# A change to a kernel

A Trainium2 kernel in Tile for eight cores. Each change is traced through the code before it is run; then its result is given, and at the end why.

## The reference

~~~python
import jax, jax.numpy as jnp
from jax import lax
import numpy as np
D_MODEL = 1024
BATCH = 1
SEQ = 512
DEPTH = 2
N_A = DEPTH // 2
N_B = DEPTH - N_A
N_DENSE = (DEPTH + 1) // 2
N_MOE = DEPTH // 2
POOL_WINDOWS = (2, 4, 8, 16)
N_POOL_GROUPS = len(POOL_WINDOWS)
GW = D_MODEL // N_POOL_GROUPS
HEAD_DIM = 64
N_HEADS = D_MODEL // HEAD_DIM
Q_BLOCK = 128
D_FF = 2816
N_EXPERTS = 8
TOP_K = 2
D_FF_EXPERT = 3584
EXPERT_BLOCK = 128
RMS_EPS = 1e-6
kernel_name = "yoco_pool_stickbreak_moe_trunk"
def rmsnorm(x, g):
    xf = x.astype(jnp.float32)
    inv = lax.rsqrt(jnp.mean(xf * xf, axis=-1, keepdims=True) + RMS_EPS)
    return (xf * inv).astype(x.dtype) * g
def multiscale_pool(h, w_groups, scale):
    B, S, D = h.shape
    hf = h.astype(jnp.float32)
    cs = jnp.cumsum(hf, axis=1)
    t = jnp.arange(S)
    pooled = []
    for gi, w in enumerate(POOL_WINDOWS):
        sl = slice(gi * GW, (gi + 1) * GW)
        csg = cs[..., sl]
        lagged = jnp.pad(csg, ((0, 0), (w, 0), (0, 0)))[:, :S]
        count = jnp.minimum(t + 1, w).astype(jnp.float32)[None, :, None]
        pooled.append((csg - lagged) / count - hf[..., sl])
    p = jnp.stack(pooled, axis=2).astype(h.dtype)
    y = jnp.einsum('bsgc,gcd->bsgd', p, w_groups).reshape(B, S, D)
    return y * scale
def stick_breaking_attention(q, k, v):
    S = q.shape[2]
    scale = HEAD_DIM ** -0.5
    outs = []
    for i in range(S // Q_BLOCK):
        L = (i + 1) * Q_BLOCK
        qb = q[:, :, i * Q_BLOCK:L]
        kb = k[:, :, :L]
        vb = v[:, :, :L]
        z = jnp.einsum('bhqd,bhkd->bhqk', qb, kb).astype(jnp.float32) * scale
        qpos = i * Q_BLOCK + jnp.arange(Q_BLOCK)
        kpos = jnp.arange(L)
        causal = kpos[None, :] < qpos[:, None]
        log_beta = jax.nn.log_sigmoid(z)
        log_keep = jnp.where(causal, log_beta - z, 0.0)
        log_after = lax.cumsum(log_keep, axis=3, reverse=True) - log_keep
        a = jnp.where(causal, jnp.exp(log_beta + log_after), 0.0)
        outs.append(jnp.einsum('bhqk,bhkd->bhqd', a.astype(vb.dtype), vb))
    return jnp.concatenate(outs, axis=2)
def split_heads(t):
    B, S, _ = t.shape
    return t.reshape(B, S, N_HEADS, HEAD_DIM).transpose(0, 2, 1, 3)
def merge_heads(t):
    B, H, S, Dh = t.shape
    return t.transpose(0, 2, 1, 3).reshape(B, S, H * Dh)
def swiglu(h, w_in, w_out):
    g, u = jnp.split(h @ w_in, 2, axis=-1)
    return (jax.nn.silu(g) * u) @ w_out
def moe_swiglu(h, w_router, w_in, w_out):
    B, S, D = h.shape
    N = B * S
    NK = N * TOP_K
    hf = h.reshape(N, D)
    logits = hf.astype(jnp.float32) @ w_router.astype(jnp.float32)
    top_v, top_e = lax.top_k(logits, TOP_K)
    gates = jax.nn.softmax(top_v, axis=-1)
    flat_e = top_e.reshape(NK).astype(jnp.int32)
    flat_g = gates.reshape(NK).astype(h.dtype)
    flat_tok = jnp.arange(NK, dtype=jnp.int32) // TOP_K
    order = jnp.argsort(flat_e)
    sorted_e = flat_e[order]
    counts = jnp.bincount(flat_e, length=N_EXPERTS).astype(jnp.int32)
    padded = (counts + EXPERT_BLOCK - 1) // EXPERT_BLOCK * EXPERT_BLOCK
    pend = jnp.cumsum(padded)
    pstart = pend - padded
    cstart = jnp.cumsum(counts) - counts
    dest = pstart[sorted_e] + jnp.arange(NK, dtype=jnp.int32) - cstart[sorted_e]
    cap = NK + N_EXPERTS * EXPERT_BLOCK
    n_blk = cap // EXPERT_BLOCK
    tok_buf = jnp.zeros((cap,), jnp.int32).at[dest].set(flat_tok[order])
    gate_buf = jnp.zeros((cap,), h.dtype).at[dest].set(flat_g[order])
    blk_start = jnp.arange(n_blk, dtype=jnp.int32) * EXPERT_BLOCK
    blk_e = jnp.minimum(jnp.searchsorted(pend, blk_start, side='right'), N_EXPERTS - 1)
    xs = hf[tok_buf].reshape(n_blk, EXPERT_BLOCK, D)
    def expert_block(args):
        xb, e = args
        g, u = jnp.split(xb @ w_in[e], 2, axis=-1)
        return (jax.nn.silu(g) * u) @ w_out[e]
    ys = lax.map(expert_block, (xs, blk_e)).reshape(cap, D)
    y = jnp.zeros_like(hf).at[tok_buf].add(ys * gate_buf[:, None])
    return y.reshape(B, S, D)
def setup_float32(seed: int = 0) -> dict:
    key = jax.random.key(0)
    ks = jax.random.split(key, 16)
    f32 = jnp.float32
    def nrm(k, shape, fan_in):
        return jax.random.normal(k, shape, f32) * (fan_in ** -0.5)
    def gain(k, shape):
        return 1.0 + 0.02 * jax.random.normal(k, shape, f32)
    return {
        "x": jax.random.normal(ks[0], (BATCH, SEQ, D_MODEL), f32),
        "g_mix": gain(ks[1], (DEPTH, D_MODEL)),
        "g_ffn": gain(ks[2], (DEPTH, D_MODEL)),
        "pool_w": nrm(ks[3], (N_A, N_POOL_GROUPS, GW, GW), GW),
        "pool_scale": gain(ks[4], (N_A, D_MODEL)),
        "g_kv": gain(ks[5], (D_MODEL,)),
        "w_kv": nrm(ks[6], (D_MODEL, 2 * D_MODEL), D_MODEL),
        "w_q": nrm(ks[7], (N_B, D_MODEL, D_MODEL), D_MODEL),
        "w_o": nrm(ks[8], (N_B, D_MODEL, D_MODEL), D_MODEL),
        "ffn_in": nrm(ks[9], (N_DENSE, D_MODEL, 2 * D_FF), D_MODEL),
        "ffn_out": nrm(ks[10], (N_DENSE, D_FF, D_MODEL), D_FF),
        "w_router": nrm(ks[11], (N_MOE, D_MODEL, N_EXPERTS), D_MODEL),
        "moe_in": nrm(ks[12], (N_MOE, N_EXPERTS, D_MODEL, 2 * D_FF_EXPERT), D_MODEL),
        "moe_out": nrm(ks[13], (N_MOE, N_EXPERTS, D_FF_EXPERT, D_MODEL), D_FF_EXPERT),
        "g_final": gain(ks[14], (D_MODEL,)),
    }
def reference_float32(x, g_mix, g_ffn, pool_w, pool_scale, g_kv, w_kv, w_q, w_o,
              ffn_in, ffn_out, w_router, moe_in, moe_out, g_final):
    k_sh = None
    v_sh = None
    for l in range(DEPTH):
        h = rmsnorm(x, g_mix[l])
        if l < N_A:
            x = x + multiscale_pool(h, pool_w[l], pool_scale[l])
        else:
            b = l - N_A
            q = split_heads(h @ w_q[b])
            o = stick_breaking_attention(q, k_sh, v_sh)
            x = x + merge_heads(o) @ w_o[b]
        h = rmsnorm(x, g_ffn[l])
        if l % 2 == 0:
            x = x + swiglu(h, ffn_in[l // 2], ffn_out[l // 2])
        else:
            x = x + moe_swiglu(h, w_router[l // 2], moe_in[l // 2], moe_out[l // 2])
        if l == N_A - 1:
            kv = rmsnorm(x, g_kv) @ w_kv
            k_part, v_part = jnp.split(kv, 2, axis=-1)
            k_sh = split_heads(k_part)
            v_sh = split_heads(v_part)
    return rmsnorm(x, g_final)
_drawn_inputs = setup_float32
def setup_float32(seed=0):
    import zlib
    import numpy as np
    out = dict(_drawn_inputs(seed))
    spreads = {}
    factors = {'g_kv': 3.289, 'g_final': 2.86}
    for name, (base, spread) in spreads.items():
        noise = np.random.default_rng([zlib.crc32(name.encode()), seed]).standard_normal(out[name].shape)
        drawn = base * np.exp(spread * noise) if base else spread * noise
        out[name] = __import__('jax').numpy.asarray(drawn.astype(out[name].dtype))
    for name, factor in factors.items():
        out[name] = (out[name] * factor).astype(out[name].dtype)
    return out
def setup_inputs():
    return {k: jnp.asarray(v).astype(jnp.bfloat16) for k, v in setup_float32(0).items()}
def reference(**inputs):
    out = reference_float32(**{k: v.astype(jnp.float32) for k, v in inputs.items()})
    return jax.tree.map(lambda v: v.astype(jnp.bfloat16), out)
~~~

## The kernel

This version passes the check below. Parts that the changes do not touch are left out, as marked.

~~~python
import numpy as np
import ml_dtypes
from concourse import mybir
import concourse.bass as bass
G8 = [list(range(8))]
ALL = ("core_a", "core_b", "hbm")
BF = mybir.dt.bfloat16
F32 = mybir.dt.float32
HF = mybir.dt.float16
AF = mybir.ActivationFunctionType
OP = mybir.AluOpType
D, S, NT = 1024, 512, 160
WIN = (2, 4, 8, 16)
EPS = 1e-6
def input_shard_spec():
    return {
        "w_q": (None, None, ALL),
        "ffn_out": (None, ALL, None),
        "moe_in": (None, ALL, None, None),
        "moe_out": (None, ALL, None, None),
    }
def _consts():
# ... lines 23 to 35 left out
    ident = np.eye(128, dtype=np.float32)
# ... lines 37 to 43 left out
    iota = np.tile(np.arange(NT, dtype=np.float32), (128, 1))
# ... lines 45 to 47 left out
def kernel(tc, ins, outs):
    nc = tc.nc
    pe, dve, act, sp, gp = nc.tensor, nc.vector, nc.scalar, nc.sync, nc.gpsimd
# ... lines 51 to 56 left out
    pers = tc.alloc_tile_pool(name="pers", bufs=1)
    big = tc.alloc_tile_pool(name="big", bufs=1)
    FB = 11 * 8192
    def pt(shape, dt, name):
        return pers.tile(shape, dt, name=name)
    def bt(shape, dt, name, off):
        return big.tile(shape, dt, name=name, offset=off)
    def ft(shape, dt, name, off):
        return big.tile(shape, dt, name=name, offset=FB + off)
    def after(dma, instr):
        tc.add_manual_dep(dma.ins, instr.ins.name, mybir.DependencyInfo(mybir.DependencyClass.Sync, mybir.DependencyReason.DATA), reason="pace")
    def order(later, earlier):
        tc.add_manual_dep(later.ins, earlier.ins.name, mybir.DependencyInfo(mybir.DependencyClass.NoSync, mybir.DependencyReason.SCHED_ONLY), reason="order")
# ... lines 70 to 72 left out
    ident, ones, esel = c1[:, 0:128], c1[:, 128:256], c1[0:96, 256:320]
# ... lines 74 to 85 left out
    gfbc = pt([128, 512], BF, "gfbc")
    wr = pt([128, 8, 8], BF, "wr")
    gw = pt([128, 8, 8], BF, "gw")
    x3f = pt([128, 8, 64], F32, "x3f")
# ... lines 90 to 102 left out
    def gload(k):
        o = vecr[8 * k:8 * k + 8, :] if k < 2 else vecs[8 * k - 16:8 * k - 8, :]
        return (gp if k < 2 else sp).dma_start(out=o, in_=gv[k].rearrange("(c p) -> c p", p=128))
    pw = ft([128, 4, 2, 256], BF, "pw", 16384)
    psbc = ft([128, 4, 256], BF, "psbc", 24576)
    sp.dma_start(out=xo[16:48], in_=x[0, bass.ds(pid * 32, 32), :])
    act.dma_start(out=xo[48:96], in_=x[0, bass.ds(pid * 32 + 240, 48), :])
    sp.dma_start(out=xo[0:16], in_=x[0, bass.ds((pid * 32 + 496) % 512, 16), :])
# ... lines 111 to 120 left out
    sp.dma_start(out=pw[:], in_=ins["pool_w"][0].rearrange("g (c p) o -> p g c o", p=128))
# ... lines 122 to 127 left out
    sp.dma_start(out=wfi[:, :, 0:352], in_=fin[:, :, bass.ds(pid * 352, 352)])
# ... lines 129 to 142 left out
        for hh in range(2):
# ... lines 144 to 148 left out
    psA = tc.alloc_tile_pool(name="psA", bufs=1, space=bass.MemoryType.PSUM)
    nps = [0]
    def ps(name, tag, bufs, shape=(128, 512)):
        nps[0] += 1
        return psA.tile(list(shape), F32, name="%s_%d" % (name, nps[0]), tag=tag, bufs=bufs)
    wm = pt([128, 128], BF, "wm")
    dve.memset(wm[:], 0.0)
    def warm(p, n, prev=None):
        for i in range(n):
            m = pe.matmul(p, lhsT=wm[:], rhs=wm[:].unsqueeze(1).broadcast_to([128, 4, 128]), start=True, stop=True)
            if prev is not None:
                order(m, prev)
                prev = None
        return m
    def gains(lo, src, n, first=None):
        p = ps("pv", "mm", 4)
        m = pe.matmul(p[:, 0:n], lhsT=src[:], rhs=ident[0:n, 0:n], start=True, stop=True)
        if first is not None:
            order(m, first)
        return dve.tensor_copy(vec[:, lo:lo + n], p[:, 0:n])
    pws = ft([128, 4, 2, 256], HF, "pws", 20480)
    def rsqrt_mean(dst, src, eng=dve):
        eng.tensor_scalar(dst, src, EPS, None, op0=OP.add)
        return gp.tensor_tensor(dst, dst, mhalf[0:dst.shape[0], 0:dst.shape[1]], op=OP.pow)
# ... lines 173 to 181 left out
    def ag_x1(h):
        ag(7 + h, x1T[h][:].rearrange("p r c t -> p r (c t)"), x1s[:, h].rearrange("p c t -> p (c t)"))
    def mixer():
# ... lines 185 to 188 left out
        for k in range(2):
# ... lines 190 to 193 left out
            order(act.copy(psbc[:, 2 * k:2 * k + 2].rearrange("p g o -> p (g o)"), p[:]), er)
        dve.reciprocal(ssx[0:96], ssx[0:96])
        eh = dve.tensor_scalar(ht[:], xo[:], ssx[0:96], None, op0=OP.mult)
        order(gains(0, vecr, 16, m), eh)
        p = pb
        warm(p[:].rearrange("p c t -> p (c t)"), 3, m)
        for c in range(8):
            m = pe.matmul(p[:, c], lhsT=ht[:, 128 * c:128 * c + 128], rhs=bandp[:, c // 2], start=True, stop=True)
        ep = dve.tensor_mul(pT[:], p[:], vec[:, 0:8].unsqueeze(2).broadcast_to([128, 8, 64]))
        for g in range(4):
            order((gp if g == 3 else dve).tensor_mul(pws[:, g], pw[:, g], psbc[:, g].unsqueeze(1).broadcast_to([128, 2, 256])), eh if g != 2 else ep)
        p = ps("px1", "mm", 4, (128, 8, 64))
        warm(p[:].rearrange("p c t -> p (c t)"), 3, m)
        for c in range(8):
            g, k = c // 2, c % 2
            pe.matmul(p[:, c], lhsT=xo[:, 128 * c:128 * c + 128], rhs=esel, start=True, stop=False)
            for ci in range(2):
                m = pe.matmul(p[:, c], lhsT=pws[:, g, ci, 128 * k:128 * k + 128], rhs=pT[:, 2 * g + ci], start=False, stop=(ci == 1))
        pv = p[:].rearrange("p c (h t) -> p c h t", h=2)
        for h in range(2):
            ex = dve.tensor_mul(x1s[:, h], pv[:, :, h], vec[:, 8:16].unsqueeze(2).broadcast_to([128, 8, 32]))
            if h == 0:
                ag_x1(0)
                wfu.append(sp.dma_start(out=wfi[:, :, 352:704], in_=fin[:, :, bass.ds(pid * 352 + 2816, 352)]))
                after(wfu[0], ex)
        act.activation(sq1[:], p[:], AF.Square)
        act.copy(x1f[:].rearrange("p c h t -> p (c h t)"), p[:].rearrange("p c t -> p (c t)"))
        trig = cc.last_trigger
# ... lines 222 to 226 left out
    def send_inv1(m):
        m, e = norm_b(0, 64, m)
        ag(9, inv1[:].rearrange("p r h t -> p r (h t)"), isd[0][:])
        ag_x1(1)
        late_loads(e)
        return m
    def norm_a(k, sq, n):
        p = ps("nc", "z1", 1)
        for c in range(8):
            pe.matmul(p[0:n, 0:1], lhsT=sq[:, c], rhs=ones[:, 0:1], start=(c == 0), stop=(c == 7))
        if k == 0:
            pw_ = act.activation(icol[0:n, 0:1], p[0:n, 0:1], AF.Sqrt, bias=eps[0:n])
            dve.reciprocal(icol[0:n, 0:1], icol[0:n, 0:1])
        else:
            pw_ = rsqrt_mean(icol[0:n, k:k + 1], p[0:n, 0:1])
        dve.tensor_scalar(dg[k][0:n, 0:n], ident[0:n, 0:n], icol[0:n, k:k + 1], None, op0=OP.mult)
        return pw_
    def norm_b(k, n, first=None):
        p = ps("nb", "z1", 1)
        m = pe.matmul(p[:, 0:n], lhsT=ones32[0:n], rhs=dg[k][0:n, 0:n], start=True, stop=True)
        if first is not None:
            order(m, first)
        return m, dve.tensor_copy(isd[k][:, 0:n], p[:, 0:n])
    at = [ft([128, 3, 256], BF, "at%d" % h, 70656 + 1536 * h) for h in range(2)]
    snd = [ft([128, 8, 8, 32], BF, "snd0", 45056), ft([128, 8, 8, 32], BF, "snd1", 38912)]
    def ffn_in(h, hook, first):
        pgs = [ps("pg", "mm", 4) for _ in range(3)]
        sgs, ev = [], []
        for k in range(2):
            for f in range(3):
                M = 128 if f < 2 else 96
# ... lines 258 to 266 left out
                if k == 0:
# ... lines 268 to 271 left out
                    sgs.append((sg, dve.tensor_mul(sg[0:M], sg[0:M], iv)))
                else:
                    ev.append(dve.tensor_mul(at[h][0:M, f].rearrange("p (r t) -> p r t", r=8), pv, sgs[f][0][0:M]))
        return ev, m
    def ffn_out(h, first=None, hook=None):
        for q in range(4):
# ... lines 278 to 280 left out
            for k in range(2):
                c = 2 * q + k
                for f in range(3):
                    M = 128 if f < 2 else 96
# ... lines 285 to 290 left out
            if q % 2:
                r = act.copy(o, i)
            else:
                r = dve.tensor_copy(o, i)
        return m, r
    cc_outs = [rs[0][:], rs[1][:], x2T[0][:], x2T[1][:], oall[0][:], hall[0][:], gall[:], x1T[0][:], x1T[1][:], inv1[:], inv2[0][:], inv2[1][:], hall[1][:], oall[1][:]]
    with tc.collective(replica_groups=G8, shared_outs=cc_outs, sems=14) as cc:
        sem = cc.sems
        def a2a(k, dst, src):
            inc = cc.remote_dma_broadcast_einops(dst, src, remote_sem=sem[k], rearrange="R p S f -> S p R f")
            cc.wait_inc(sem[k], inc, acquire=[dst])
        def ag(k, dst, src, pat="R p f -> S p R f"):
            inc = cc.remote_dma_broadcast_einops(dst, src, remote_sem=sem[k], repeat=pat)
            cc.wait_inc(sem[k], inc, acquire=[dst])
        m = mixer()
        W1IN = ins["moe_in"][0, 0].rearrange("(c p) f -> p c f", p=128)
        W2IN = ins["moe_out"][0, 0].rearrange("(j c p) d -> j p c d", p=128, c=4)
        def woff(k):
            if k < 11:
                return 8192 * k
            if k < 16:
                return FB + 8192 * (k - 11)
            return 8192 * (k - 16)
        def wload(k, tagn=""):
            if k < 14:
                i, u = k // 2, k % 2
                t = bt([128, 8, 512], BF, "w%d%s" % (k, tagn), woff(k))
                d = [sp.dma_start(out=t[:, 4 * a:4 * a + 4], in_=W1IN[:, 4 * a:4 * a + 4, 3584 * u + 512 * i:3584 * u + 512 * i + 512]) for a in range(2)] if k in HALF else [sp.dma_start(out=t[:], in_=W1IN[:, :, 3584 * u + 512 * i:3584 * u + 512 * i + 512])]
            else:
                t = bt([128, 4, 1024], BF, "w%d%s" % (k, tagn), woff(k))
                d = [sp.dma_start(out=t[:], in_=W2IN[k - 14])]
            return t, d
        wt = {}
        HALF = (4, 5)
        def load(ks, ev, ev2=None):
            for k in ks:
                wt[k], ds = wload(k)
                for a, d in enumerate(ds):
                    after(d, ev2 if a and ev2 is not None else ev)
        sq2 = [ft([128, 8, 32], BF, "sq2%d" % h, 14336 + 512 * h) for h in range(2)]
        def send_inv2(h, first):
            m, e = norm_b(1 + h, 32, first)
            ag(10 + h, inv2[h][:], isd[1 + h][:, 0:32])
            return m, e
        def sum_x2(h, first=None, nw=3):
            p = ps("sx", "z0" if h == 0 else "mm", 1 if h == 0 else 4)
            if first is not None and nw:
                first = warm(p[:], nw, first)
            for r in range(8):
                m = pe.matmul(p[:, 0:256], lhsT=ident, rhs=rs[h][:, r], start=(r == 0), stop=(r == 7))
                if r == 0 and first is not None:
                    order(m, first)
            pv = p[:, 0:256].rearrange("p (c t) -> p c t", c=8)
            e = dve.tensor_add(x2b[h][:], pv, x1f[:, :, h])
            ag(2 + h, x2T[h][:], x2b[h][:].rearrange("p c t -> p (c t)"))
            act.activation(sq2[h][:], x2b[h][:], AF.Square)
            order(dve.tensor_add(x2f[:, :, h], pv, x1f[:, :, h]), e)
            return m, e
        def hook0(f, k, m, ev):
            return send_inv1(m) if (f, k) == (0, 0) else None
        def fold(k, e):
            gk = [vec[:, 16:24], vec[:, 24:32], vec[:, 24:32]]
            e2 = dve.tensor_mul(wqs[:, k], wqr[:, k], gk[k].unsqueeze(2).broadcast_to([128, 8, 128]))
            order(e2, e)
            return e2
        def gains2(m):
            gains(16, vecs, 24, m)
            return None
# ... lines 359 to 362 left out
        def hook1(f, k, m, ev):
            if (f, k) == (1, 1):
                m, e = sum_x2(0, m, 0)
                load(range(1, 2), e)
                order(dve.tensor_mul(gw[:], wr[:], vec[:, 32:40].unsqueeze(2).broadcast_to([128, 8, 8])), e)
                return m
            if (f, k) == (2, 1):
                norm_a(1, sq2[0], 32)
                return None
# ... lines 372 to 380 left out
        vt = [ft([128, 2, 128], HF, "vt%d" % h, 26624 + 512 * h) for h in range(2)]
        spt = [ft([128, 2, 2 + 2 * h, 256], HF, "sp%d" % h, 27648 + 2048 * h) for h in range(2)]
        aT = [ft([128, 2, 2 + 2 * h, 256], HF, "aT%d" % h, 45056 + 2048 * h) for h in range(2)]
        os_ = [pt([128, 8, 32], BF, "os%d" % h) for h in range(2)]
        def qk_mm(h, pqk, k, prev):
            xh = x2T[h][:].rearrange("p r (c t) -> p r c t", c=8)
            for c in range(8):
                m = pe.matmul(pqk[:, 256 * k:256 * k + 256], lhsT=wqs[:, k, c], rhs=xh[:, :, c], start=(c == 0), stop=(c == 7))
                if c == 0:
                    order(m, prev)
            return m
        def qk_out(h, pqk):
            iv = inv2[h][:].rearrange("p r t -> p (r t)")
            dve.scalar_tensor_tensor(qT[h][:], pqk[:, 0:256], 0.125, iv, op0=OP.mult, op1=OP.mult)
            dve.tensor_mul(kT[h][:], pqk[:, 256:512], iv)
        def values(h, prev):
# ... lines 397 to 406 left out
            for t in range(2):
                mb = pe.matmul(pvt[:, 128 * t:128 * t + 128], lhsT=vT[:, 128 * t:128 * t + 128], rhs=ident, start=True, stop=True)
            act.copy(vt[h][:].rearrange("p t d -> p (t d)"), pvt[:, 0:256])
            return m
        def zmm(pz, h, hd, j, last, prev=None):
            nb = 2 + 2 * h
            b = 64 * hd
            kk = kT[j // 2][b:b + 64, 128 * (j % 2):128 * (j % 2) + 128]
            lo = 128 if j == nb - 1 else 0
            diag = j >= nb - 2
            m = pe.matmul(pz[:, j, lo:256], lhsT=kk, rhs=qT[h][b:b + 64, lo:256], start=True, stop=(last and not diag))
            if prev is not None:
                order(m, prev)
            if diag:
                m = pe.matmul(pz[:, j, lo:lo + 128], lhsT=ident, rhs=maskn, start=False, stop=last)
            return m
        def attn_a(h, prev):
            nb = 2 + 2 * h
            for hd in range(2):
                pz = ps("pz%d" % hd, "z%d" % hd, 1, (128, nb, 256))
                if h:
                    for i in range(2):
                        warm(pz[:, 2 * i:2 * i + 2].rearrange("p j t -> p (j t)"), 1, m if hd else prev)
                for j in range(nb):
                    m = zmm(pz, h, hd, j, True, prev if j == 0 else None)
                act.activation(spt[h][:, hd, 0:nb - 1], pz[:, 0:nb - 1], AF.Softplus)
                act.activation(spt[h][:, hd, nb - 1, 128:256], pz[:, nb - 1, 128:256], AF.Softplus)
            return m
        def attn_b(h, prev=None, mid=None):
            nb = 2 + 2 * h
            for hd in range(2):
                pz = ps("pc%d" % hd, "z%d" % hd, 1, (128, nb, 256))
                for j in range(nb):
                    lo = 128 if j == nb - 1 else 0
                    zmm(pz, h, hd, j, False, prev if j == 0 else None)
                    m = pe.matmul(pz[:, j, lo:256], lhsT=negT, rhs=spt[h][:, hd, j, lo:256], start=False, stop=(j == nb - 1))
                    for jj in range(j + 1, nb):
                        lo2 = 128 if jj == nb - 1 else 0
                        m = pe.matmul(pz[:, j, lo2:256], lhsT=negO, rhs=spt[h][:, hd, jj, lo2:256], start=False, stop=(jj == nb - 1))
                prev = m if mid is None or hd else mid(m)
                act.activation(aT[h][:, hd, 0:nb - 1], pz[:, 0:nb - 1], AF.Exp)
                act.activation(aT[h][:, hd, nb - 1, 128:256], pz[:, nb - 1, 128:256], AF.Exp)
            return m
        def attn_c(h, prev):
            nb = 2 + 2 * h
            po = ps("pav", "mm", 4)
            for hd in range(2):
                b = 64 * hd
                for j in range(nb):
                    lo = 128 if j == nb - 1 else 0
                    m = pe.matmul(po[b:b + 64, lo:256], lhsT=vt[j // 2][:, j % 2, b:b + 64], rhs=aT[h][:, hd, j, lo:256], start=(j == 0), stop=(j == nb - 1))
                    if j == 0:
                        order(m, prev)
            return m, dve.tensor_copy(os_[h][:], po[:, 0:256].rearrange("p (r t) -> p r t", r=8))
# ... lines 461 to 477 left out
        a2a(4, oall[0][:], os_[0][:])
        after(sp.dma_start(out=wo[:], in_=ins["w_o"][0].rearrange("(c p) d -> p c d", p=128)), e)
        load(range(4, 5), ei, e)
        w5 = e
# ... lines 482 to 492 left out
        for h in range(2):
            for c in range(8):
                lo = 64 * (c % 4) + 32 * h
                for r in range(8):
                    m = pe.matmul(px[c // 4][:, lo:lo + 32], lhsT=wo[:, r, 128 * c:128 * c + 128], rhs=oall[h][:, r], start=(r == 0), stop=(r == 7))
                    if r == 0:
                        order(m, mx)
# ... lines 500 to 505 left out
        dve.tensor_add(xa, px[0][:, 0:256], fa)
        act.activation(sa, xa, AF.Square)
        dve.tensor_add(xb, px[1][:, 0:256], fb)
        act.activation(sb, xb, AF.Square)
        px3t = ps("px3t", "mm", 4)
        warm(px3t[:], 3, mx)
        for c in range(8):
            hh, cl = c // 4, c % 4
            m = pe.matmul(px3t[64 * hh:64 * hh + 64, 128 * cl:128 * cl + 128], lhsT=x3T[:, c], rhs=ident, start=True, stop=True)
        plog = ps("plog", "mm", 4)
        for hh in range(2):
            for c in range(8):
                mm = pe.matmul(plog[64 * hh:64 * hh + 64, 0:8], lhsT=x3T[:, c], rhs=gw[:, c], start=(c == 0), stop=(c == 7))
                if c + hh == 0:
                    order(mm, m)
            for c in range(8):
                mm = pe.matmul(plog[64 * hh:64 * hh + 64, 8:9], lhsT=sq3[:, c], rhs=ones[:, 0:1], start=(c == 0), stop=(c == 7))
        pwm = ps("pwm", "z0", 1)
        warm(pwm[:], 11, mm)
# ... lines 525 to 533 left out
        ga = pt([128, 4, 8], F32, "ga")
        e = dve.tensor_scalar(gs[:, 8:9], plog[:, 8:9], EPS, None, op0=OP.add)
        order(e, eh)
        order(gp.tensor_tensor(gs[:, 8:9], gs[:, 8:9], mhalf[:, 0:1], op=OP.pow), trig)
        order(dve.max(v8[:], plog[:, 0:8]), e)
        dve.max_index(i8[:], v8[:], plog[:, 0:8])
        dve.tensor_scalar(gt[:, 0:1], v8[:, 0:1], v8[:, 1:2], 0.5, op0=OP.subtract, op1=OP.mult)
        dve.tensor_copy(i8f[:], i8[:])
        act.activation(gt[:, 1:2], gt[:, 0:1], AF.Tanh, scale=gs[:, 8:9])
        for k in range(2):
            dve.tensor_scalar(ga[:, k], iota[:, 0:8], i8f[:, k:k + 1], 0.5, op0=OP.is_equal, op1=OP.mult)
        dve.tensor_add(ga[:, 2], ga[:, 0], ga[:, 1])
        dve.tensor_sub(ga[:, 3], ga[:, 0], ga[:, 1])
        e = dve.scalar_tensor_tensor(gs[:, 0:8], ga[:, 3], gt[:, 1:2], ga[:, 2], op0=OP.mult, op1=OP.add)
        order(dve.tensor_mul(hs[:, 256:512], px3t[:, 256:512], g1bc[:, 256:512]), e)
        for i in range(2):
            order(dve.tensor_add(x3f[:, 4 * i:4 * i + 4].rearrange("p c t -> p (c t)"), px[i][:, 0:256], (fa, fb)[i]), e)
        ag(6, gall[:], gs[:])
        ag(12, hall[1][:], hs[:, 256:512])
        load(range(7, 16), e)
    psA.release()
    psB = tc.alloc_tile_pool(name="psB", bufs=1, space=bass.MemoryType.PSUM)
    def ps2(name, tag, bufs, shape=(128, 512)):
        nps[0] += 1
        return psB.tile(list(shape), F32, name="%s_%d" % (name, nps[0]), tag=tag, bufs=bufs)
# ... lines 559 to 562 left out
    gme = gall[:, :, bass.ds(pid, 1)].rearrange("p r a -> p (r a)")
    e = dve.tensor_scalar(sel[:], gme, 0.0, None, op0=OP.is_gt)
    dve.memset(scum[:, 0:1], 0.0)
    dve.tensor_tensor_scan(scum[:, 1:9], sel[:], sel[:], 0.0, op0=OP.add, op1=OP.bypass)
    order(dve.tensor_copy(ge[:], gme), e)
    ppos = ps2("ppos", "f", 1)
    pe.matmul(ppos[:, 0:8], lhsT=bdT, rhs=sel[:], start=True, stop=False)
    pe.matmul(ppos[:, 0:8], lhsT=bd1, rhs=scum[:, 0:8], start=False, stop=True)
    pcnt = ps2("pcnt", "f", 1)
    pe.matmul(pcnt[:, 0:1], lhsT=bd1, rhs=scum[:, 8:9], start=True, stop=True)
    cnt = pt([128, 1], mybir.dt.int32, "cnt")
    off = pt([128, 8], F32, "off")
    dve.tensor_scalar(off[:], sel[:], -1e4, 1e4, op0=OP.mult, op1=OP.add)
    dve.tensor_add(pos[:], ppos[:, 0:8], off[:])
    P = ft([128, 8, NT], HF, "P", 40960)
    PGT = ft([128, 2, 512], BF, "PGT", 43520)
    Xe = ft([128, 8, NT], HF, "Xe", 45568)
    acts = ft([128, 28, NT], BF, "acts", 48128)
    PG = ft([64, 8, NT], BF, "PG", 71936)
    for r in range(8):
        ep = (gp if r == 7 else dve).tensor_scalar(P[:, r], iota, pos[:, r:r + 1], gall[:, r, 8:9], op0=OP.is_equal, op1=OP.mult)
        if r == 6:
            order(dve.tensor_scalar(cnt[:], pcnt[:, 0:1], float(NT), None, op0=OP.is_gt), ep)
    pxs = [ps2("pxe%d" % b, "yt"[b // 2], 2, (128, NT)) for b in range(4)]
    for r in range(8):
        for i in range(2):
            for hh in range(2):
                pe.matmul(pxs[2 * i + hh][:], lhsT=hall[0][64 * hh:64 * hh + 64, r, 128 * i:128 * i + 128], rhs=P[64 * hh:64 * hh + 64, r], start=(r == 0), stop=(r == 7))
    for i in range(2):
        dve.tensor_copy(Xe[:, i], pxs[2 * i][:])
        act.copy(Xe[:, 4 + i], pxs[2 * i + 1][:])
    pxs = [ps2("pxf%d" % hh, "gu", 3, (128, 2, NT)) for hh in range(2)]
    for i in range(2):
        for r in range(8):
            for hh in range(2):
                pe.matmul(pxs[hh][:, i], lhsT=hall[1][64 * hh:64 * hh + 64, r, 128 * i:128 * i + 128], rhs=P[64 * hh:64 * hh + 64, r], start=(r == 0), stop=(r == 7))
    dve.tensor_copy(Xe[:, 2:4], pxs[0][:])
    act.copy(Xe[:, 6:8], pxs[1][:])
    def combine(e):
        for r in range(8):
            order(dve.tensor_scalar(PG[:, r], iota[0:64], pos[0:64, r:r + 1], ge[0:64, r:r + 1], op0=OP.is_equal, op1=OP.mult), e)
    def combine_t(prev):
        pgt = [ps2("pgt", "t", 2) for _ in range(2)]
        for r in range(8):
            m = pe.matmul(pgt[0][:, 64 * r:64 * r + 64], lhsT=PG[:, r, 0:128], rhs=ident[0:64, 0:64], start=True, stop=True)
            order(m, prev)
            prev = m
        for r in range(8):
            for q in range(4):
                m = pe.matmul(pgt[1][32 * q:32 * q + 32, 64 * r:64 * r + 64], lhsT=PG[:, r, 128:160], rhs=ident[0:64, 0:64], start=True, stop=True)
                order(m, prev)
                prev = m
        act.copy(PGT[:, 0], pgt[0][:])
        act.copy(PGT[:, 1], pgt[1][:])
        return prev
    for i in range(7):
        for k in (2 * i, 2 * i + 1):
            if k not in wt:
                wt[k], d = wload(k)
        for s in range(4):
            f = 4 * i + s
            if f == 4:
                combine(ea)
            if f == 20:
                loads, (rv,) = nc.values_load_multi_w_load_instructions(cnt[0:1, 0:1], min_val=0, max_val=1)
            nxt = combine_t(mg) if f == 12 else None
            pg = ps2("pgu", "gu", 3, (128, 2, NT))
            for u in range(2):
                for c in range(8):
                    mg = pe.matmul(pg[:, u], lhsT=wt[2 * i + u][:, c, 128 * s:128 * s + 128], rhs=Xe[:, c], start=(c == 0), stop=(c == 7))
                    if nxt is not None:
                        order(mg, nxt)
                        nxt = None
            sg = ft([128, NT], F32, "sgm%d" % f, 74496 + 640 * (f % 3))
            act.activation(sg[:], pg[:, 0], AF.Silu)
            ea = dve.tensor_mul(acts[:, f], sg[:], pg[:, 1])
    for k in range(16, 21):
        wt[k], d = wload(k)
    yacc = bt([128, 8, 512], BF, "yacc", 8192 * 9)
    dve.memset(yacc[:], 0.0)
    SEGS = ((0, 4), (4, 2), (6, 1), (7, 1))
    last = [None]
    def seq(m, end=None):
        if last[0] is not None:
            order(m, last[0])
        last[0] = end or m
        return m
    def main_rows(k):
        c0, n = SEGS[k]
        N, d0 = 128 * n, 128 * c0
        pm = ps2("pm", "y", 2)
        fs = [*range(14), *range(24, 28), *range(14, 24)] if k == 0 else list(range(28))
        for f in fs:
            m = pe.matmul(pm[:, 0:N], lhsT=acts[:, f, 0:128], rhs=wt[14 + f // 4][:, f % 4, d0:d0 + N], start=(f == 0), stop=(f == fs[-1]))
            if k > 1 or (k == 0 and f == 24):
                seq(m)
            if k == 0 and f in (13, 27):
                last[0] = m
            if k == 0 and f == 14:
                seq(m)
                last[0] = None
        return pm, m
    pm0, m = main_rows(0)
    for ld in loads:
        if ld.ins.engine == mybir.EngineType.SP:
            order(ld, m)
    tc.mark_branch_hint_location("more", rv, mybir.ALL_ENGINES)
    N2 = S - NT
    CUT = ((0, NT), (NT, NT), (2 * NT, N2 - 2 * NT))
    KT = ((0, 128), (128, 128), (256, N2 - 256))
    with tc.If(rv > 0, label="more"):
        P2 = bt([128, 8, N2], HF, "P2", 40960)
        Xe2 = bt([128, 8, N2], HF, "Xe2", 46592)
        PG2 = bt([64, 8, N2], BF, "PG2", 52224)
        PGT2 = bt([128, 3, 512], BF, "PGT2", 57856)
        acts2 = ft([128, 28, N2], BF, "acts2", 0)
        pos2 = pt([128, 8], F32, "pos2")
        for i, (c0, n) in enumerate(CUT):
            dve.tensor_scalar(pos2[:], pos[:], -float(NT * (i + 1)), None, op0=OP.add)
            for r in range(8):
                dve.tensor_scalar(P2[:, r, c0:c0 + n], iota[:, 0:n], pos2[:, r:r + 1], gall[:, r, 8:9], op0=OP.is_equal, op1=OP.mult)
                dve.tensor_scalar(PG2[:, r, c0:c0 + n], iota[0:64, 0:n], pos2[0:64, r:r + 1], ge[0:64, r:r + 1], op0=OP.is_equal, op1=OP.mult)
        for c in range(8):
            b, cl = 64 * (c // 4), c % 4
            p = ps2("px2", "gu", 3)
            for r in range(8):
                pe.matmul(p[:, 0:N2], lhsT=hall[cl // 2][b:b + 64, r, 128 * (cl % 2):128 * (cl % 2) + 128], rhs=P2[b:b + 64, r], start=(r == 0), stop=(r == 7))
            dve.tensor_copy(Xe2[:, c], p[:, 0:N2])
        for k, (k0, kn) in enumerate(KT):
            p = ps2("pgt2", "t", 2)
            for r in range(8):
                pe.matmul(p[0:kn, 64 * r:64 * r + 64], lhsT=PG2[:, r, k0:k0 + kn], rhs=ident[0:64, 0:64], start=True, stop=True)
            act.copy(PGT2[0:kn, k], p[0:kn])
        for f in range(28):
            wf = bt([128, 2, 8, 128], BF, "wf%d" % f, 62464 + 4096 * (f % 2))
            for u in range(2):
                sp.dma_start(out=wf[:, u], in_=W1IN[:, :, 3584 * u + 128 * f:3584 * u + 128 * f + 128])
            pg = [ps2("pg2", "gu", 3) for _ in range(2)]
            for u in range(2):
                for c in range(8):
                    pe.matmul(pg[u][:, 0:N2], lhsT=wf[:, u, c], rhs=Xe2[:, c], start=(c == 0), stop=(c == 7))
            sg = bt([128, N2], F32, "sg2%d" % f, 70656)
            act.activation(sg[:], pg[0][:, 0:N2], AF.Silu)
            dve.tensor_mul(acts2[:, f], sg[:], pg[1][:, 0:N2])
        ys2 = bt([128, 3, 1024], BF, "ys2", 40960)
        for d in range(2):
            for k, (k0, kn) in enumerate(KT):
                p = ps2("py2", "gu", 3)
                for f in range(28):
                    pe.matmul(p[0:kn], lhsT=acts2[:, f, k0:k0 + kn], rhs=wt[14 + f // 4][:, f % 4, 512 * d:512 * d + 512], start=(f == 0), stop=(f == 27))
                act.copy(ys2[0:kn, k, 512 * d:512 * d + 512], p[0:kn])
        for c in range(8):
            p = ps2("ps2c", "t", 2)
            for k, (k0, kn) in enumerate(KT):
                pe.matmul(p[:], lhsT=ys2[0:kn, k, 128 * c:128 * c + 128], rhs=PGT2[0:kn, k], start=(k == 0), stop=(k == 2))
            dve.tensor_copy(yacc[:, c], p[:])
    ysc, land = [], []
    for k, (c0, n) in enumerate(SEGS):
        ysc.append(ft([128, 8, n, 64], BF, "ysc%d" % k, 63744 + 1024 * c0))
        land.append(bt([128, 8, n, 64], BF, "land%d" % k, 8192 * 10 + 1024 * c0))
    outf = [bt([128, 8, 256], BF, "outf%d" % k, 8192 * 5 + 4096 * k) for k in range(2)]
    with tc.collective(replica_groups=G8, shared_outs=[t[:] for t in land + outf], sems=6) as cc2:
        xf = ft([128, 8, 64], BF, "xf", 76416)
        jf = ft([128, 8, 64], BF, "jf", 40960)
        inf_ = pt([128, 1], F32, "inf")
        fs = pt([128, 512], BF, "fs")
        pss = ps2("pss", "f", 1)
        def combine_seg(k):
            c0, n = SEGS[k]
            pf = ps2("pf", "gu", 3)
            for r in range(8):
                seq(pe.matmul(pf[:, 0:64 * n], lhsT=ident, rhs=land[k][:, r].rearrange("p c t -> p (c t)"), start=(r == 0), stop=(r == 7)))
            xk = xf[:, c0:c0 + n].rearrange("p c t -> p (c t)")
            dve.tensor_add(xk, pf[:, 0:64 * n], x3f[:, c0:c0 + n].rearrange("p c t -> p (c t)"))
            act.activation(jf[:, c0:c0 + n].rearrange("p c t -> p (c t)"), xk, AF.Square)
        def token_major(cs):
            for c in cs:
                hh, cl = c // 4, c % 4
                seq(pe.matmul(pxo[64 * hh:64 * hh + 64, 128 * cl:128 * cl + 128], lhsT=xf[:, c], rhs=ident, start=True, stop=True))
        def scatter(k):
            c0, n = SEGS[k]
            if k == 3:
                pq = [ps2("psq", "gu", 3), ps2("psq", "y", 2)]
                for a in range(2):
                    seq(pe.matmul(pq[a][:, 0:256], lhsT=ident, rhs=yacc[:, 7, 256 * a:256 * a + 256], start=True, stop=False))
                for a in range(2):
                    ts = slice(256 * a, 256 * a + 256)
                    for u in range(2):
                        seq(pe.matmul(pq[a][:, 0:256], lhsT=ysl[k][:, u], rhs=PGT[:, u, ts], start=False, stop=(u == 1)))
                    o = ysc[k][:, 4 * a:4 * a + 4, 0]
                    i = pq[a][:, 0:256].rearrange("p (r t) -> p r t", r=4)
                    if a:
                        act.copy(o, i)
                    else:
                        dve.tensor_copy(o, i)
            for i in range(n if k < 3 else 0):
                psc = ps2("psc", "gu", 3)
                for u in range(2):
                    m = pe.matmul(psc[:], lhsT=ysl[k][:, u, 128 * i:128 * i + 128], rhs=PGT[:, u], start=(u == 0), stop=(u == 1))
                    if k > 1:
                        seq(m)
                dve.tensor_add(ysc[k][:, :, i], psc[:].rearrange("p (r t) -> p r t", r=8), yacc[:, c0 + i].rearrange("p (r t) -> p r t", r=8))
            inc = cc2.remote_dma_broadcast_einops(land[k][:].rearrange("p r c t -> p r (c t)"), ysc[k][:].rearrange("p r c t -> p r (c t)"), remote_sem=cc2.sems[k], rearrange="R p S f -> S p R f")
            cc2.wait_inc(cc2.sems[k], inc, acquire=[land[k][:]])
        ysl = []
        for k, (c0, n) in enumerate(SEGS):
            N, d0 = 128 * n, 128 * c0
            pr = ps2("pr", "t", 2)
            for f in range(28):
                q = 32 * (f % 4)
                m = pe.matmul(pr[q:q + 32, 0:N], lhsT=acts[:, f, 128:160], rhs=wt[14 + f // 4][:, f % 4, d0:d0 + N], start=(f < 4), stop=(f >= 24))
                if k > 1:
                    seq(m)
            if k > 0:
                scatter(k - 1)
            if k > 1:
                combine_seg(k - 2)
            pm = pm0 if k == 0 else main_rows(k)[0]
            ysl.append(ft([128, 2, N], BF, "ysl%d" % k, 57088 + 512 * c0))
            dve.tensor_copy(ysl[k][:, 1], pr[:, 0:N])
            ey = act.copy(ysl[k][:, 0], pm[:, 0:N])
            if k == 0:
                order(act.activation(dum[:], eps[:], AF.Sqrt), ey)
        pxo = ps2("pxo", "t", 2)
        token_major(range(6))
        scatter(3)
        combine_seg(2)
        token_major((6,))
        combine_seg(3)
        token_major((7,))
        for hh in range(2):
            for c in range(8):
                pe.matmul(pss[64 * hh:64 * hh + 64, 0:1], lhsT=jf[:, c], rhs=ones[:, 0:1], start=(c == 0), stop=(c == 7))
        act.activation(inf_[:], pss[:, 0:1], AF.Sqrt, bias=eps[:])
        dve.reciprocal(inf_[:], inf_[:])
        ov = out[0].rearrange("(b r t) d -> b t r d", b=2, t=32)
        for k in range(2):
            cs = slice(256 * k, 256 * k + 256)
            dve.scalar_tensor_tensor(fs[:, cs], pxo[:, cs], inf_[:, 0:1], gfbc[:, cs], op0=OP.mult, op1=OP.mult)
            inc = cc2.remote_dma_broadcast_einops(outf[k][:], fs[:, cs], remote_sem=cc2.sems[4 + k], repeat="R p f -> S p R f")
            cc2.wait_inc(cc2.sems[4 + k], inc, acquire=[outf[k][:]])
    for k in range(2):
        for hh in range(2):
            for b in range(2):
                (sp if b else act).dma_start(out=ov[b][:, :, 512 * hh + 256 * k:512 * hh + 256 * k + 256], in_=outf[k][64 * hh + 32 * b:64 * hh + 32 * b + 32])
    psB.release()
    big.release()
    pers.release()
~~~

## The check

Each version is built for the chip and then run in the instruction-level simulator with its race detector on. The run must end, and the outputs must be finite and agree with the reference within bounds. A version can fail by a data race, a semaphore race, a deadlock, NaN or inf, wrong values, a read of memory that it has not written, or a refusal by the build. The simulator fills memory that was never written with NaN and refuses most reads of bytes that still belong to an earlier tile. Tile gives a tile its slot at its first write; tiles of one tag take their slots in the order in which the code first writes them, while other ready work may be reordered; a deadlock over slots is found when the kernel is built.

## Change 1, to the kernel above

~~~diff
--- before.py
+++ after.py
@@ -641,6 +641,11 @@
     yacc = bt([128, 8, 512], BF, "yacc", 8192 * 9)
     dve.memset(yacc[:], 0.0)
     SEGS = ((0, 4), (4, 2), (6, 1), (7, 1))
+    CH = (0, 1, 4, 5, 2, 6, 3, 7)
+    def seg(t, k):
+        n = t.shape[1] // 8
+        v = t.rearrange("p (h c) -> p h c", h=2) if len(t.shape) == 2 else t.rearrange("p (h c) t -> p h c t", h=2)
+        return v[:, :, 0:2 * n] if k == 0 else v[:, :, 2 * n:3 * n] if k == 1 else v[:, k - 2:k - 1, 3 * n:4 * n]
     last = [None]
     def seq(m, end=None):
         if last[0] is not None:
@@ -649,11 +654,11 @@
         return m
     def main_rows(k):
         c0, n = SEGS[k]
-        N, d0 = 128 * n, 128 * c0
+        N = 128 * n
         pm = ps2("pm", "y", 2)
         fs = [*range(14), *range(24, 28), *range(14, 24)] if k == 0 else list(range(28))
         for f in fs:
-            m = pe.matmul(pm[:, 0:N], lhsT=acts[:, f, 0:128], rhs=wt[14 + f // 4][:, f % 4, d0:d0 + N], start=(f == 0), stop=(f == fs[-1]))
+            m = pe.matmul(pm[:, 0:N].rearrange("p (h d) -> p h d", h=2 if k < 2 else 1), lhsT=acts[:, f, 0:128], rhs=seg(wt[14 + f // 4][:, f % 4], k), start=(f == 0), stop=(f == fs[-1]))
             if k > 1 or (k == 0 and f == 24):
                 seq(m)
             if k == 0 and f in (13, 27):
@@ -720,31 +725,40 @@
     for k, (c0, n) in enumerate(SEGS):
         ysc.append(ft([128, 8, n, 64], BF, "ysc%d" % k, 63744 + 1024 * c0))
         land.append(bt([128, 8, n, 64], BF, "land%d" % k, 8192 * 10 + 1024 * c0))
-    outf = [bt([128, 8, 256], BF, "outf%d" % k, 8192 * 5 + 4096 * k) for k in range(2)]
-    with tc.collective(replica_groups=G8, shared_outs=[t[:] for t in land + outf], sems=6) as cc2:
+    outf = bt([128, 8, 514], BF, "outf", 8192 * 5)
+    res = bt([128, 8, 512], BF, "res", 8192 * 7)
+    with tc.collective(replica_groups=G8, shared_outs=[t[:] for t in land + [outf]], sems=7) as cc2:
         xf = ft([128, 8, 64], BF, "xf", 76416)
         jf = ft([128, 8, 64], BF, "jf", 40960)
         inf_ = pt([128, 1], F32, "inf")
-        fs = pt([128, 512], BF, "fs")
+        fs = pt([128, 514], BF, "fs")
         pss = ps2("pss", "f", 1)
+        def early(i, lo, hi, ks):
+            p = ps2("pxe", "gu", 3)
+            token_major(p, ks)
+            dve.tensor_mul(fs[:, lo:hi], p[:, lo:hi], gfbc[:, lo:hi])
+            gather(i, fs[:, lo:hi], lo, hi)
         def combine_seg(k):
             c0, n = SEGS[k]
             pf = ps2("pf", "gu", 3)
             for r in range(8):
                 seq(pe.matmul(pf[:, 0:64 * n], lhsT=ident, rhs=land[k][:, r].rearrange("p c t -> p (c t)"), start=(r == 0), stop=(r == 7)))
-            xk = xf[:, c0:c0 + n].rearrange("p c t -> p (c t)")
-            dve.tensor_add(xk, pf[:, 0:64 * n], x3f[:, c0:c0 + n].rearrange("p c t -> p (c t)"))
-            act.activation(jf[:, c0:c0 + n].rearrange("p c t -> p (c t)"), xk, AF.Square)
-        def token_major(cs):
-            for c in cs:
-                hh, cl = c // 4, c % 4
-                seq(pe.matmul(pxo[64 * hh:64 * hh + 64, 128 * cl:128 * cl + 128], lhsT=xf[:, c], rhs=ident, start=True, stop=True))
+            hv = {"h": 2 if k < 2 else 1}
+            dve.tensor_add(xf[:, c0:c0 + n].rearrange("p (h c) t -> p h c t", **hv), pf[:, 0:64 * n].rearrange("p (h c t) -> p h c t", t=64, **hv), seg(x3f[:], k))
+            act.activation(jf[:, c0:c0 + n].rearrange("p c t -> p (c t)"), xf[:, c0:c0 + n].rearrange("p c t -> p (c t)"), AF.Square)
+        def token_major(p, ks):
+            for i in ks:
+                hh, cl = CH[i] // 4, CH[i] % 4
+                seq(pe.matmul(p[64 * hh:64 * hh + 64, 128 * cl:128 * cl + 128], lhsT=xf[:, i], rhs=ident, start=True, stop=True))
+        def gather(i, src, lo, hi):
+            inc = cc2.remote_dma_broadcast_einops(outf[:, :, lo:hi], src, remote_sem=cc2.sems[4 + i], repeat="R p f -> S p R f")
+            cc2.wait_inc(cc2.sems[4 + i], inc, acquire=[outf[:, :, lo:hi]])
         def scatter(k):
             c0, n = SEGS[k]
             if k == 3:
                 pq = [ps2("psq", "gu", 3), ps2("psq", "y", 2)]
                 for a in range(2):
-                    seq(pe.matmul(pq[a][:, 0:256], lhsT=ident, rhs=yacc[:, 7, 256 * a:256 * a + 256], start=True, stop=False))
+                    seq(pe.matmul(pq[a][:, 0:256], lhsT=ident, rhs=yacc[:, CH[7], 256 * a:256 * a + 256], start=True, stop=False))
                 for a in range(2):
                     ts = slice(256 * a, 256 * a + 256)
                     for u in range(2):
@@ -761,16 +775,18 @@
                     m = pe.matmul(psc[:], lhsT=ysl[k][:, u, 128 * i:128 * i + 128], rhs=PGT[:, u], start=(u == 0), stop=(u == 1))
                     if k > 1:
                         seq(m)
-                dve.tensor_add(ysc[k][:, :, i], psc[:].rearrange("p (r t) -> p r t", r=8), yacc[:, c0 + i].rearrange("p (r t) -> p r t", r=8))
+                dve.tensor_add(ysc[k][:, :, i], psc[:].rearrange("p (r t) -> p r t", r=8), yacc[:, CH[c0 + i]].rearrange("p (r t) -> p r t", r=8))
             inc = cc2.remote_dma_broadcast_einops(land[k][:].rearrange("p r c t -> p r (c t)"), ysc[k][:].rearrange("p r c t -> p r (c t)"), remote_sem=cc2.sems[k], rearrange="R p S f -> S p R f")
             cc2.wait_inc(cc2.sems[k], inc, acquire=[land[k][:]])
         ysl = []
         for k, (c0, n) in enumerate(SEGS):
-            N, d0 = 128 * n, 128 * c0
+            N = 128 * n
+            if k == 3:
+                early(0, 0, 256, range(4))
             pr = ps2("pr", "t", 2)
             for f in range(28):
                 q = 32 * (f % 4)
-                m = pe.matmul(pr[q:q + 32, 0:N], lhsT=acts[:, f, 128:160], rhs=wt[14 + f // 4][:, f % 4, d0:d0 + N], start=(f < 4), stop=(f >= 24))
+                m = pe.matmul(pr[q:q + 32, 0:N].rearrange("p (h d) -> p h d", h=2 if k < 2 else 1), lhsT=acts[:, f, 128:160], rhs=seg(wt[14 + f // 4][:, f % 4], k), start=(f < 4), stop=(f >= 24))
                 if k > 1:
                     seq(m)
             if k > 0:
@@ -783,28 +799,28 @@
             ey = act.copy(ysl[k][:, 0], pm[:, 0:N])
             if k == 0:
                 order(act.activation(dum[:], eps[:], AF.Sqrt), ey)
-        pxo = ps2("pxo", "t", 2)
-        token_major(range(6))
+        early(1, 256, 384, (4, 5))
         scatter(3)
         combine_seg(2)
-        token_major((6,))
+        pxo = ps2("pxo", "t", 2)
+        token_major(pxo, (6,))
         combine_seg(3)
-        token_major((7,))
+        token_major(pxo, (7,))
+        dve.tensor_mul(fs[:, 384:512], pxo[:, 384:512], gfbc[:, 384:512])
         for hh in range(2):
             for c in range(8):
                 pe.matmul(pss[64 * hh:64 * hh + 64, 0:1], lhsT=jf[:, c], rhs=ones[:, 0:1], start=(c == 0), stop=(c == 7))
         act.activation(inf_[:], pss[:, 0:1], AF.Sqrt, bias=eps[:])
-        dve.reciprocal(inf_[:], inf_[:])
-        ov = out[0].rearrange("(b r t) d -> b t r d", b=2, t=32)
-        for k in range(2):
-            cs = slice(256 * k, 256 * k + 256)
-            dve.scalar_tensor_tensor(fs[:, cs], pxo[:, cs], inf_[:, 0:1], gfbc[:, cs], op0=OP.mult, op1=OP.mult)
-            inc = cc2.remote_dma_broadcast_einops(outf[k][:], fs[:, cs], remote_sem=cc2.sems[4 + k], repeat="R p f -> S p R f")
-            cc2.wait_inc(cc2.sems[4 + k], inc, acquire=[outf[k][:]])
-    for k in range(2):
-        for hh in range(2):
-            for b in range(2):
-                (sp if b else act).dma_start(out=ov[b][:, :, 512 * hh + 256 * k:512 * hh + 256 * k + 256], in_=outf[k][64 * hh + 32 * b:64 * hh + 32 * b + 32])
+        dve.reciprocal(fs[:, 512:514].bitcast(F32), inf_[:])
+        gather(2, fs[:, 384:514], 384, 514)
+    ov = out[0].rearrange("(b r t) d -> b t r d", b=2, t=32)
+    for r in range(8):
+        dve.tensor_scalar(res[:, r], outf[:, r, 0:512], outf[:, r, 512:514].bitcast(F32), None, op0=OP.mult)
+        if r % 2:
+            for hh in range(2):
+                for b in range(2):
+                    p = 64 * hh + 32 * b
+                    (sp if b else act).dma_start(out=ov[b][:, r - 1:r + 1, 512 * hh:512 * hh + 512], in_=res[p:p + 32, r - 1:r + 1])
     psB.release()
     big.release()
     pers.release()
~~~

### Trace

**Step 1. The hunks in order.**
- H1: adds `CH` and `seg`, views of `wt[...]` and `x3f`.
- H2: `main_rows` writes `pm` through an (h, d) view, with `seg` as rhs.
- H3: one `outf` of [128, 8, 514] at 40960; new `res` at 57344; `sems=7`; `fs` of 514 columns; new `early` (tag "gu") and `gather`; `combine_seg` and `token_major` index through `seg` and `CH`; `yacc[:, CH[7]]`.
- H4: `yacc[:, CH[c0 + i]]`; `early(0, ...)` at k=3; `pr` in (h, d) form.
- H5: `early(1, ...)`, `pxo` allocated later, reciprocal written into `fs[:, 512:514]`, third gather, and a final scale into `res` with 16 stores.

**Step 2. Does `seg` give the same chunk order as `CH`?**
For `wt[14 + f // 4][:, f % 4]` the shape is [128, 1024], so n=128 and v is [128, 2, 512].
k=0 takes `v[:, :, 0:256]`, chunks 0, 1, 4, 5. k=1 takes 256:384, chunks 2, 6. k=2 takes `v[:, 0:1, 384:512]`, chunk 3. k=3 takes `v[:, 1:2, 384:512]`, chunk 7.
`CH = (0, 1, 4, 5, 2, 6, 3, 7)` cut by `SEGS` (0,4), (4,2), (6,1), (7,1) is the same list.
For `x3f[:]`, [128, 8, 64], n=1 and v is [128, 2, 4, 64]; the slices 0:2, 2:3 and 3:4 with one h give the same chunks.

**Step 3. Matmul shapes.**
k=0: out `pm[:, 0:512]` as [128, 2, 256], rhs [128, 2, 256]. k=1: [128, 2, 128] on both sides. k=2 and 3: [128, 1, 128] on both sides.
The output is 512 fp32 at most and contiguous, so one bank holds it. `pr[q:q+32, 0:N]` has the same form on 32-partition quadrants, with start at f<4 and stop at f>=24, once per quadrant. N still exists where `ysl` needs it; `d0` has no remaining reader in these two places. Shapes agree.

**Step 4. Does `scatter` follow the permuted order?**
`ysl[k][:, u, 128 * i:...]` is chunk `CH[c0+i]`. `yacc[:, c]` is written in natural order by the If block, or is zero from the memset, so `yacc[:, CH[c0 + i]]` pairs them. For k=3, CH[7]=7, which matches.

**Step 5. `combine_seg`.**
k=0: pf[:, 0:256] as "p (h c t)" with h=2, t=64 gives c=2: [128, 2, 2, 64]. `xf[:, 0:4]` gives the same, and `seg(x3f[:], 0)` gives the same.
k=1: [128, 2, 1, 64] for all three. k=2, 3: [128, 1, 1, 64].
Three free dimensions at most, and (c t) is contiguous. Only one tensor input is in PSUM, as VectorE requires. Natural x3f chunks meet land chunks in `CH` order.
`jf` is in `CH` order too, but `pss` sums all eight, so the order does not matter there.

**Step 6. `token_major` and the columns of `early`.**
early(0): i=0..3, chunks 0, 1, 4, 5, so (hh, cl) = (0,0), (0,1), (1,0), (1,1): both halves, columns 0:256. The read is `p[:, 0:256]`, all written.
early(1): chunks 2, 6, cl=2, columns 256:384, both halves.
pxo: i=6 is chunk 3 and i=7 is chunk 7, cl=3, columns 384:512, the range read.
Could a later start=True in the same bank spoil an earlier result? It clears bits, not data, and every matmul here is a one-matmul group, so nothing accumulates afterwards.

**Step 7. Is `xf` written before each read?**
The loop at k=2 runs `combine_seg(0)`, writing xf[:, 0:4]; early(0) stands at the head of k=3. The loop at k=3 runs `combine_seg(1)`, writing xf[:, 4:6]; early(1) follows the loop. `combine_seg(2)` precedes `(6,)` and `combine_seg(3)` precedes `(7,)`. Every read has its writer ahead in the code.

**Step 8. PSUM slots and the `seq` chain: can they lock?**
Banks: f 1, y 2, t 2, gu 3, total 8, unchanged.
"gu" first writes in code order: four psc (k=1); two psc and pf0 (k=2); pxe, psc, pf1 (k=3); pxe, psq[0], pf2, pf3.
The k=3 pxe takes a slot whose prior reader is the k=2 psc add, which depends on nothing later. psc of segment 2 needs a slot released by the second k=2 psc; pf1 needs pf0, whose reader is the DVE add, itself a predecessor of early(0). The second pxe needs the first pxe's `tensor_mul`, which needs only four matmuls already ahead in the chain. psq[0] needs psc2's add, pf2 needs pf1's add, pf3 needs the second pxe's multiply.
"t": pr0 to pr3, then pxo, which needs pr2's copy to `ysl[2]`, a read in trip k=2. No edge points backwards along `seq`, which follows code order.

**Step 9. Space and overlap of `outf` and `res`.**
outf: 8*514*2 = 8224, so 40960..49184, 32 bytes into w6's range (49152). res: 57344..65536. yacc starts at 73728 and land at 81920. Weights 16..20 end at 40960, so `outf` does not touch them; 14 and 15 lie beyond FB.
w5, w6 and w7 are read only in the gate/up loop, and P2, ys2, PGT2 and wf only inside the If; all are earlier tiles. Remote arrival into `outf` begins sooner, at gather 0, but `outf` is declared in `shared_outs` at the same collective entry as `land`, which is hit sooner still.
`fs` grows by four bytes before padding; no total can be formed.

**Step 10. Gathers and semaphores.**
Indices 4+i for i=0, 1, 2 give 4, 5, 6, and `sems=7`. Segments use 0..3, so no two streams share one. Destinations 0:256, 256:384 and 384:514 are disjoint and cover all 514 columns. Sources: fs[:, 0:256], then 256:384, then 384:514, each written before its gather; later DVE writes touch other columns.
Waits: each is preceded in code by the same core's send, symmetrically on all cores, so no core waits for a send that sits behind its own wait.
Is a slice of a shared output accepted as destination? The Trainium skill does not say; the slice keeps [128, 8, f] with contiguous rows, the form the other gathers use.

**Step 11. The bitcasts.**
`fs[:, 512:514]` starts at byte 1024, a multiple of 4, and becomes [128, 1] fp32. `outf[:, r, 512:514]` starts at 1028r+1024, also a multiple of 4; the tensor's row is 4112 bf16, an even count. The Trainium skill requires an operand to start at a multiple of its element size, and both do. The scalar is fp32 and per partition, as `tensor_scalar` takes it. The bytes pass through the bf16 broadcast uncast, since both ends are BF.

**Step 12. Final scaling and stores.**
`res[:, r]` reads all 512 columns, so it depends on all three acquires, plus 512:514 from the third. pss rows are 64hh+token, the same rows as outf, so the reciprocal matches its token. Stores occur at r=1, 3, 5, 7 and cover r-1 and r: [32, 2, 512] on both sides, columns 512hh onwards, token b*256+32r+t. All eight ranks are covered.
The old code multiplied by the reciprocal before one rounding; now x*g is rounded to bf16 and then scaled and rounded again. That is one extra bf16 rounding.

**Step 13. Weighing.**
No fault emerged. The riskiest new access is the fp32 view of `outf[:, r, 512:514]`, fed by slice gathers; `gather(2, fs[:, 384:514], 384, 514)` after the reciprocal, with its own semaphore and acquire, closes it. What remains is builder treatment of sliced shared outputs and bitcast views. The forecast is a pass.

Verdict before the run: it passes the check (chance of passing: 83 in 100).

### Result

The version produced NaN or inf.

~~~text
concourse.bass_interp.WorkerFailure: Worker process crashed during simulation: 2 (exit code 1), 6 (exit code 1)
Worker 2 raised bass_rust.NonfiniteError: fs_2897 has 2 nan elements, 0.01201923076923077%
(The other workers' errors are in this exception's `raised`, and on stderr.)
~~~

## Trying a fix

The message says that `fs_2897` has 2 NaN elements, 0.01201923 per cent; 2 divided by that share is 16640 = 128 * 130, the bf16 elements of `fs[:, 384:514]`, the source of the third gather. It is printed for worker 2; worker 6 also crashed. `dve.reciprocal(fs[:, 512:514].bitcast(F32), inf_[:])` stores one fp32 as two bf16 columns. The upper half is a finite bf16, but the lower half holds arbitrary mantissa bits, and those read as bf16 NaN when bits 7 to 14 are ones and a lower bit is set. Step 11 accepted that view by alignment alone. A repair must send the reciprocal precisely as finite bf16 values: its rounded value plus the rounded remainder, added in fp32 after arrival. One bf16 alone would add a whole rounding error. The receiving bitcast must go too; `off`, idle since `pos`, holds the sums.

~~~diff
--- before.py
+++ after.py
@@ -812,9 +812,12 @@
                 pe.matmul(pss[64 * hh:64 * hh + 64, 0:1], lhsT=jf[:, c], rhs=ones[:, 0:1], start=(c == 0), stop=(c == 7))
         act.activation(inf_[:], pss[:, 0:1], AF.Sqrt, bias=eps[:])
-        dve.reciprocal(fs[:, 512:514].bitcast(F32), inf_[:])
+        dve.reciprocal(inf_[:], inf_[:])
+        dve.tensor_copy(fs[:, 512:513], inf_[:])
+        dve.tensor_sub(fs[:, 513:514], inf_[:], fs[:, 512:513])
         gather(2, fs[:, 384:514], 384, 514)
     ov = out[0].rearrange("(b r t) d -> b t r d", b=2, t=32)
+    dve.tensor_add(off[:], outf[:, :, 512], outf[:, :, 513])
     for r in range(8):
-        dve.tensor_scalar(res[:, r], outf[:, r, 0:512], outf[:, r, 512:514].bitcast(F32), None, op0=OP.mult)
+        dve.tensor_scalar(res[:, r], outf[:, r, 0:512], off[:, r:r + 1], None, op0=OP.mult)
         if r % 2:
             for hh in range(2):
~~~

Both transported columns are now numeric bf16 values, finite whenever the reciprocal is, and their sum keeps about 16 bits. The widths stay 514 and 130, the semaphores stay seven, and `off` adds no space; its last reader is the sum into `pos`. The add waits for the third gather through its acquire. What could still fail lies behind the first fault: the early sliced gathers, or the second bf16 rounding of the output against the bounds. Neither looks likely. Chance of passing: 86 in 100.

The patched version passed the check.

The run confirms that the NaN is gone and that the values stay within bounds; the patched version was not run on a chip. Nothing extra is ordered. It gives up the exact fp32 reciprocal for about 16 bits. Corrections: "A repair must send the reciprocal precisely as finite bf16 values" is too strong, since an fp32 view of the gather would be finite too; and "by alignment alone" omits that step 11 also weighed shape and cast.

## Why change 1 failed

The rule that decides the case is that the simulator tests a source under the dtype with which it is sent, as the message shows by counting elements of `fs`. The two elements are one token: `pss` is filled for `hh` 0 and 1 from the same `jf`, so each value stands in two partitions. Before the change the reciprocal stayed on its core as `inf_`, a [128, 1] fp32 tile, and the last gathers sent only finished bf16 outputs.

The Trainium skill's DMA page makes a cast depend on differing dtypes; both ends are bf16. On a chip the bytes would be copied unchanged, so only the checker objects. The patch removes the NaN patterns that the check reads, and mends nothing that a chip would have got wrong.

The trace in hindsight. Step 11 stood at the very place. It said "The bytes pass through the bf16 broadcast uncast, since both ends are BF", which holds for the transport. It did not ask what the two bf16 halves are to the check. The check as printed lists "NaN or inf" among the failures without limiting it to the outputs, and the operand of `gather(2, ...)` is bf16. The dtype stood in the code; that a tile is tested on its way to the outputs is shown by the message.

Writing out the two halves would have shown it: the lower one has an all-ones bf16 exponent about once in 256. With 512 tokens over eight cores, a miss on every one is unlikely.

Step 13 named the fp32 view of `outf[:, r, 512:514]` as the riskiest access, but closed it on the order of the gather, which was never the danger; its "No fault emerged" was false. The extra rounding of step 12 stays in the patched version, which passes with it.

To carry over. When a change packs fp32 values into a bf16 tile through a bitcast and then sends them under the bf16 dtype, ask what each half reads as under the checker's NaN test. Sending the rounded value and its remainder as two numeric bf16 columns, and adding them in fp32 on arrival, keeps both finite.
